# A change to a kernel

A Trainium2 kernel in raw Bass. Each change is traced through the code before it is run; then its result is given, and at the end why.

## The inputs

From the reference program:

~~~python
D_MODEL = 2048
BATCH = 1
SEQ = 256
DEPTH = 1
ATTN_WIDTH = D_MODEL // 2
ATTN_HEAD_DIM = 128
N_ATTN_HEADS = ATTN_WIDTH // ATTN_HEAD_DIM
SSM_WIDTH = D_MODEL - ATTN_WIDTH
SSM_HEAD_DIM = 64
N_SSM_HEADS = SSM_WIDTH // SSM_HEAD_DIM
N_SSM_GROUPS = 2
SSM_HEADS_PER_GROUP = N_SSM_HEADS // N_SSM_GROUPS
D_STATE = 128
SSM_CONV = 4
SSM_CHUNK = 256
SSM_CONV_CH = SSM_WIDTH + 2 * N_SSM_GROUPS * D_STATE
MOBA_BLOCK = 256
MOBA_TOPK = 3
MOBA_Q_CHUNK = 32
REL_BUCKETS = 32
REL_MAX_DIST = 128
FFN_DIM = 5632
FFN_CONV = 3
IN_COLS = 3 * ATTN_WIDTH + 2 * SSM_WIDTH + 2 * N_SSM_GROUPS * D_STATE + N_SSM_HEADS
EPS = 1e-6
GRID_W = 64
MEM_LEN = 256
NA_HEADS = 8
NA_HEAD_DIM = 128
NA_WIDTH = NA_HEADS * NA_HEAD_DIM
NA_ROWS_MAX = 8
NA_COLS = 16
MLA_HEADS = 8
MLA_Q_RANK = 512
MLA_KV_RANK = 256
MLA_NOPE_DIM = 128
MLA_ROPE_DIM = 64
MLA_V_DIM = 128
MLA_QK_DIM = MLA_NOPE_DIM + MLA_ROPE_DIM
MLA_WIDTH = MLA_HEADS * MLA_V_DIM
ROPE_THETA = 10000.0
Q_BLOCK = 128
X_HEADS = 4
def setup_inputs(seed=0):
    out = dict(first_inputs(seed))
    for name, value in second_inputs(seed + 1).items():
        if name != "x":
            out[name + "_2"] = value
    return out
def setup_inputs(seed=0):
    import zlib
    import numpy as np
    out = dict(_drawn_inputs(seed))
    spreads = {}
    factors = {'norm_mix_g': 2.761,
     'conv_ssm_b': 8.0,
     'd_skip': 4.111,
     'ssm_norm_g': 3.47,
     'norm_ffn_g': 3.278,
     'conv_ffn_b': 8.0,
     'ln_mix_2': 2.926,
     'q_norm_2': 8.0,
     'kv_norm_2': 4.916,
     'na_out_norm_2': 5.122,
     'mla_out_norm_2': 5.479,
     'ln_mem_2': 8.0,
     'mem_norm_2': 8.0,
     'ln_ffn_2': 5.037,
     'final_norm_2': 2.789}
    for name, (base, spread) in spreads.items():
        noise = np.random.default_rng([zlib.crc32(name.encode()), seed]).standard_normal(out[name].shape)
        drawn = base * np.exp(spread * noise) if base else spread * noise
        out[name] = __import__('jax').numpy.asarray(drawn.astype(out[name].dtype))
    for name, factor in factors.items():
        out[name] = (out[name] * factor).astype(out[name].dtype)
    return out
~~~

## The kernel

This version passes the check below. Parts that the changes do not touch are left out, as marked.

~~~python
from contextlib import ExitStack
import numpy as np
import concourse.bass as bass
from concourse import mybir
F32 = mybir.dt.float32
F32R = mybir.dt.float32r
I32 = mybir.dt.int32
ALU = mybir.AluOpType
ACT = mybir.ActivationFunctionType
AX_X = mybir.AxisListType.X
P = 128
D = 2048
S = 256
# ... lines 14 to 26 left out
GRID = 64
# ... lines 28 to 40 left out
for _name, _n in GROUPS:
    G0[_name] = _g
    _g += _n
ADA_ORDER = [1, 0, 2, 4, 3, 5]
ADA_PSUM = 7
ADA_RINGS = [(80, [13312, 14336, 8192, 9216]), (112, [13312, 14336, 0, 1024]), (140, [13312, 14336, 10240, 15360]),
             (160, [13312, 14336, 6144, 7168]), (192, [13312, 14336])]
ADA_AT, ADA_TURN, ADA_LAST, ADA_SEM = [], [], [], []
_count, _user, _n = [0] * 4, [None] * 4, 0
for _end, _places in ADA_RINGS:
    for _k in range(_end - _n):
        _i = _k % len(_places)
        _count[_i] += 1
        ADA_AT.append(_places[_i])
        ADA_TURN.append(_count[_i])
        ADA_LAST.append(_user[_i])
        ADA_SEM.append(_i)
        _user[_i] = _n + _k
    _n = _end
ADA_Z, ADA_Q, ADA_X = 80, 112, 140
VEC = [("c", 16), ("b_ada", 96), ("mix_g", 16), ("attn_g", 8), ("ssm_g", 8), ("cs_w", 48),
       ("cs_b", 12), ("dskip", 8), ("ffn_g", 16), ("cf_b", 88), ("cf_w", 264),
       ("fin_g", 16), ("lnmix_g", 16), ("q_g", 4), ("kv_g", 2), ("na_g", 8), ("mla_g", 8),
       ("lnmem_g", 16), ("mem_g", 16), ("lnffn_g", 16), ("dtb", 16), ("alog", 16)]
V0, _v = {}, 0
for _name, _n in VEC:
    V0[_name] = _v
    _v += _n
NVEC = _v
CONST = [("tri", 256), ("after", 128), ("ident", 128), ("cos", 256), ("sin", 256), ("rot", 128), ("fold", 32)]
C0, _c = {}, 0
for _name, _n in CONST:
    C0[_name] = _c
    _c += _n
NCONST = _c
SPLITS = [("mem", 4, 1), ("mix", 4, 1), ("moba", 2, 0), ("mixs", 2, 0), ("moba2", 6, 0), ("lnmix", 4, 1),
          ("qkv", 2, 1), ("na", 8, 0), ("mla", 8, 0), ("lnmem", 4, 1), ("xo", 5, 0), ("lnffn", 4, 1)]
AL0, TMP0, _a, _t = {}, {}, 0, 0
for _name, _n, _ring in SPLITS:
    AL0[_name], TMP0[_name] = _a, _t
    _a += _n
    _t += _n * _ring
def al_before(name):
    return AL0[name]
def moba_at(u):
    return AL0["moba"] + u if u < 2 else AL0["moba2"] + u - 2
def tmp_before(name):
    return TMP0[name]
K0 = {"mem": 0, "mix": 4, "ffn": 8, "lnmix": 12, "qkv": 20, "lnmem": 22, "lnffn": 26}
NORM = {_n: _i + 1 for _i, _n in enumerate(["mem", "mix", "mixs", "moba", "ffn", "lnmix", "qkv", "na", "mla",
                                            "lnmem", "lnffn"])}
def win2_group(g):
    return G0["wc"] + g if g < 2 else G0["wk"] + g
def win2_pair(g, s):
    return G0["wq"] + s if g == 2 else G0["wk"] + 2 * (g - 3) + s
WHOLE = {"wa2": 2, "wb2": 2, "xq": 1, "xo": 1}
def pair_group(name, g, s):
    return G0[name] + WHOLE[name] + 2 * (g - WHOLE[name]) + s
BESIDE2 = {**{_i: [H0["win2"] + 56 + _i] for _i in range(8)},
           8: [H0["uq"], H0["uq"] + 1], 9: [H0["uq"] + 2, H0["uq"] + 3], 10: [H0["uq"] + 4, H0["uq"] + 5],
           11: ["rot", H0["ukv"]], **{_i: [H0["ukv"] + _i - 11] for _i in range(12, 18)},
           18: [H0["wa2"] + 3], 19: [H0["wa2"] + 4], 20: [H0["wa2"] + 5, H0["wa2"] + 6],
           **{_i: [H0["wa2"] + _i - 14] for _i in range(21, 32)}}
def ssm_until(h):
    return H0["qkv"] + 6 + 26 * h // 16
def moba_until(i):
# ... lines 107 to 114 stand in the diff
        if a <= h <= b:
            return n0 + (n1 - n0) * (h - a) // (b - a)
def block_program(nc, stream, ada, xT, memT, vecs, consts, onehot, relb, rpb_dram, fin_row, out, rel_small,
                  rel_dram, k_dram, v_dram):
    ctx = ExitStack()
    with ctx:
        def sb(name, shape, dt=F32):
            return ctx.enter_context(nc.sbuf_tensor(name, shape, dt))
        def sem(name):
            return ctx.enter_context(nc.semaphore(name))
        raw = sb("raw", [P, RAW, TILE])
        w_hi = sb("w_hi", [P, SLOTS, HALF], F32R)
        w_lo = sb("w_lo", [P, SLOTS, HALF], F32R)
        res = sb("res", [P, 16, S])
        a_both = sb("a_both", [P, 16, 2, S], F32R)
        a_hi, a_lo = a_both[:, :, 0, :], a_both[:, :, 1, :]
        arena = sb("arena", [P, 15 * 1024])
        work = sb("work", [P, 4096])
        rstd = sb("rstd", [P, 3 * S])
        vec = sb("vec", [P, NVEC])
        con = sb("con", [P, NCONST])
        ones = sb("ones", [P, P])
        mod = sb("mod", [P, 6, 16])
        small = sb("small", [P, 64])
        stage_v = sb("stage_v", [P, 1024])
        dts = sb("dts", [P, 12, 32])
        folded = sb("folded", [P, 2, 64])
        def region(r, chunks=8, at=0):
            a = r * 2048 + at * S
            return arena[:, a:a + chunks * S].rearrange("p (c t) -> p c t", t=S)
        hidden = arena[:, 0:FC * S].rearrange("p (c t) -> p c t", t=S)
        ada_acc = arena[:, 11264:13312]
        gain_row = arena[:, 11264:13312].rearrange("p (q n) -> p q n", q=4)
        q_r, k_r = region(0), region(1)
        v_r = arena[:, 4096:6144].rearrange("p (t n) -> p t n", t=2)
        xs_r, z_r, bc_r = region(3), region(4), region(5, 4)
        ckv_r, qn_r, kn_r = region(3), region(4), region(5)
        v2_r = arena[:, 12288:14336].rearrange("p (t n) -> p t n", t=2)
        qx_r, kx_r = region(0, 16), region(2, 16)
        vx_r = arena[:, 8192:12288].rearrange("p (t n) -> p t n", t=2)
        tab_hot, tab_rel = arena[0:32, 6144:6656], arena[0:32, 6656:6664]
        sq = work[:, 0:2048].rearrange("p (r n) -> p r n", r=2)
        tmp = work[:, 2048:4096].rearrange("p (r n) -> p r n", r=2)
        bias = work[:, 0:1024].rearrange("p (r n) -> p r n", r=2)
        logit = work[:, 1024:2048].rearrange("p (r n) -> p r n", r=2)
# ... lines 160 to 166 stand in the diff
        tab_row = stage_v[0:8, 0:REL]
        dt_row = stage_v[0:16, REL:REL + S]
        def xtok(t, lo, n):
            half, at = lo // 512, lo % 512
            return stage_v[:, lo:lo + n] if t == 0 else v_r[:, half, 512 + at:512 + at + n]
        scratch = arena[:, 14336:15360]
        row_a, row_b, row_c = rstd[:, 0:S], rstd[:, S:2 * S], rstd[:, 2 * S:3 * S]
        def part(k):
            return stage_v[:, k * S:(k + 1) * S]
        def part2(k):
            return scratch[:, k * S:(k + 1) * S]
        fin_ln = small[:, 48:64]
        fin_sq, fin_v, fin_u, fin_y = small[:, 48:56], small[:, 56:58], small[:, 58:60], small[:, 60:62]
        def res_tok(q):
            return res[:, 4 * q:4 * q + 4, :].rearrange("p (t c) n -> p t (c n)", t=2)
        def turned_quad(q):
            return ps[:, 4 + 2 * (q % 2):6 + 2 * (q % 2), :]
        def tok(i, t):
            return small[:, 40 + 4 * i + t:41 + 4 * i + t]
        def over_chunks(row, n):
            return row.unsqueeze(1).broadcast_to([P, n, S])
        def sq2(k, n=4):
            return sq[:, k % 2, 0:n * S].rearrange("p (c t) -> p c t", t=S)
        def tmp_of(k):
            return tmp[:, k % 2, :].rearrange("p (c t) -> p c t", t=S)
        def head_gain(h):
            return col("na_g", h) if h < 8 else col("mla_g", h - 8)
        def x_out():
            return ps[:, 6:8, :].rearrange("p b (c t) -> p (b c) t", t=S)
        def ffn_pair(p):
            return work[:, 2048 + p % 4 * 512:2560 + p % 4 * 512].rearrange("p (c t) -> p c t", t=S)
        def early(k):
            return arena[:, 10240 + k * S:10240 + (k + 1) * S]
        def ada_part(p):
            return ps[:, 4 + 2 * p:6 + 2 * p, :].rearrange("p b n -> p (b n)")
        def stage(g):
            return arena[:, g * 1024:(g + 1) * 1024]
        s_const, s_vec, first_landed = sem("s_const"), sem("s_vec"), sem("first_landed")
        s_res = [sem(f"s_res{q}") for q in range(4)]
        s_mem = [sem(f"s_mem{q}") for q in range(4)]
        raw_landed = [sem(f"raw_landed{i}") for i in range(RAW)]
        ada_landed = [sem(f"ada_landed{i}") for i in range(4)]
        hi_ready, lo_ready = sem("hi_ready"), sem("lo_ready")
        half_used = sem("half_used")
        evac = [sem("evac0"), sem("evac1")]
        evac_b = sem("evac_b")
        ones_ready = sem("ones_ready")
        ada_used, ada_summed, mod_ready = sem("ada_used"), sem("ada_summed"), sem("mod_ready")
        dve_step = sem("dve_step")
        fold_ready, dts_ready, zsq_ready = sem("fold_ready"), sem("dts_ready"), sem("zsq_ready")
        tmp_ready, ah_ready, al_ready = sem("tmp_ready"), sem("ah_ready"), sem("al_ready")
        hid_ready, hs_ready, hl_ready = sem("hid_ready"), sem("hs_ready"), sem("hl_ready")
        silu_ready = sem("silu_ready")
        scr_stored, rel_landed = sem("scr_stored"), sem("rel_landed")
        rel_ps, rel_row = sem("rel_ps"), sem("rel_row")
        bias_landed = [sem("bias_landed0"), sem("bias_landed1")]
        spill = [sem(f"spill{g}") for g in range(8)]
        reload_done, y_scaled = sem("reload_done"), sem("y_scaled")
        s_ready, max_ready, exp_done, p_ready = (sem("s_ready"), sem("max_ready"),
                                                 sem("exp_done"), sem("p_ready"))
        pt_ready, pt_copied, o_ready, o_evac = (sem("pt_ready"), sem("pt_copied"),
                                                sem("o_ready"), sem("o_evac"))
        c_ready = sem("c_ready")
        dt_exp, dt_done = sem("dt_exp"), sem("dt_done")
        dt_copied, dt_turned = sem("dt_copied"), sem("dt_turned")
        xt_ready, xt_copied, gram_ready, gram_masked = (sem("xt_ready"), sem("xt_copied"),
                                                        sem("gram_ready"), sem("gram_masked"))
        seg_ready, seg_summed, decay_ready, m_ready, y_ready, y_done = (
            sem("seg_ready"), sem("seg_summed"), sem("decay_ready"), sem("m_ready"),
            sem("y_ready"), sem("y_done"))
# ... lines 237 to 260 left out
        def low_sums(g):
            return work[:, 2048 + g % 2 * 1024:3072 + g % 2 * 1024].rearrange("p (c t) -> p c t", t=S)
# ... lines 263 to 266 left out
        def ada_slot(n):
            at = ADA_AT[n] - 15360
            return arena[:, ADA_AT[n]:ADA_AT[n] + 1024] if at < 0 else work[:, 3072 + at:4096 + at]
# ... lines 270 to 277 left out
        def head_state(c):
            return ps[:, 4 + c % 2, 0:S]
# ... lines 280 to 383 left out
        def _(act):
# ... lines 385 to 411 left out
            def operand(name, q, at, free):
# ... lines 413 to 415 left out
                act.copy(a_hi[:, at:at + 4, :], tmp_of(k)).then_inc(ah_ready, 1)
# ... lines 417 to 441 left out
            def head_operand(u, queries, at, gain, free):
# ... lines 443 to 446 left out
                act.activation(a_hi[:, at, :], o, ACT.Copy, scale=gain).then_inc(ah_ready, 1)
# ... lines 448 to 594 left out
            for tt in range(2):
                for hf in range(2):
                    act.wait_ge(xt_ready, 2 * tt + hf + 1)
                    act.copy(xtok(tt, hf * 512, 512), ps[:, 4 + 2 * tt + hf, :]).then_inc(xt_copied, 1)
# ... lines 599 to 609 left out
            act.wait_ge(y_ready, STATE_HEADS)
# ... lines 611 to 925 left out
            def fin2_square(q, t):
                at = 2048 + q % 2 * 1024 + 512 * t
                act.activation(work[:, at:at + 512], res_tok(q)[:, t, :], ACT.Square,
# ... lines 929 to 952 left out
        def _(pe):
# ... lines 954 to 957 left out
            def half_T(h, out4, c0, first, last, chunks=4, i=None, step=0):
# ... lines 959 to 961 left out
                for k in range(2):
                    for f in range(chunks):
                        o, w = out4[:, f, :], cols(k, f)
                        pe.matmul(o, w_hi[:, h % SLOTS, w], a_hi[:, c0 + k, :], start=first and k == 0 and f % 2 == 0,
                                  stop=False, skip_group_check=True)
                        pe.matmul(o, w_hi[:, h % SLOTS, w], a_lo[:, c0 + k, :], start=False, stop=False,
                                  skip_group_check=True)
                wait_half(h, i, step)
                for k in range(2):
                    for f in range(chunks):
                        mm = pe.matmul(out4[:, f, :], w_lo[:, h % SLOTS, cols(k, f)], a_hi[:, c0 + k, :], start=False,
                                       stop=last and k == 1, skip_group_check=True)
                mm.then_inc(half_used, 1)
            def half_chunks(h, g, c0, first, last, chunks_ready):
# ... lines 976 to 978 left out
                for k in range(2):
                    pe.wait_ge(fh_ready, chunks_ready + k)
                    for f in range(4):
                        pe.matmul(acc_two(g)[:, f, 0, :], w_hi[:, h % SLOTS, cols(k, f)], a_hi[:, c0 + k, :],
                                  start=first and k == 0, stop=False, skip_group_check=True)
                    pe.wait_ge(fl_ready, chunks_ready + k)
                    for f in range(4):
                        pe.matmul(acc_two(g)[:, f, 1, :], w_hi[:, h % SLOTS, cols(k, f)], a_lo[:, c0 + k, :],
                                  start=False, stop=last and k == 1, skip_group_check=True)
                wait_half(h)
                for k in range(2):
                    for f in range(4):
                        mm = pe.matmul(acc_two(g)[:, f, 0, :], w_lo[:, h % SLOTS, cols(k, f)], a_hi[:, c0 + k, :],
                                       start=False, stop=last and k == 1, skip_group_check=True)
                mm.then_inc(half_used, 1)
            def two_halves(h, g, c0, first, last, i=None, step=0, turned=0):
                def cols(k, f):
                    return slice(k * 512 + f * P, k * 512 + (f + 1) * P)
                for s in range(2):
                    wait_high(h + s, i, step)
                    for k in range(2):
                        for f in range(4):
                            pe.matmul(acc_two(g + turned)[:, f], w_hi[:, (h + s) % SLOTS, cols(k, f)],
                                      a_both[:, c0 + 2 * s + k], start=first and s == 0 and k == 0, stop=False,
                                      skip_group_check=True)
                for s in range(2):
                    wait_half(h + s, i, step)
                    for k in range(2):
                        for f in range(4):
                            mm = pe.matmul(acc_two(g + turned)[:, f, 0, :], w_lo[:, (h + s) % SLOTS, cols(k, f)],
                                           a_hi[:, c0 + 2 * s + k, :], start=False, stop=last and s == 1 and k == 1,
                                           skip_group_check=True)
                    mm.then_inc(half_used, 1)
            def half_pair(h, G, c0, first, last):
# ... lines 1013 to 1015 left out
                for k in range(4):
                    for f in range(2):
                        pe.matmul(acc_pair(G)[:, f], w_hi[:, h % SLOTS, cols(k, f)], a_both[:, c0 + k],
                                  start=first and k == 0, stop=False, skip_group_check=True)
                wait_half(h)
                for k in range(4):
                    for f in range(2):
                        mm = pe.matmul(acc_pair(G)[:, f, 0, :], w_lo[:, h % SLOTS, cols(k, f)], a_hi[:, c0 + k, :],
                                       start=False, stop=last and k == 3, skip_group_check=True)
                mm.then_inc(half_used, 1)
            def in_pairs(name, n, per, at=0):
# ... lines 1027 to 1030 left out
                half_pair(h, G, at + 4 * step, step == 0, step == per // 2 - 1)
# ... lines 1032 to 1037 left out
            def half_N(h, out2, c0, first, last, i=None, step=0):
                wait_high(h, i, step)
                for k in range(2):
                    for t in range(2):
                        w, a = slice(k * 512, k * 512 + 512), slice(t * P, (t + 1) * P)
                        pe.matmul(out2[:, t, :], a_hi[:, c0 + k, a], w_hi[:, h % SLOTS, w],
                                  start=first and k == 0, stop=False, skip_group_check=True)
                        pe.matmul(out2[:, t, :], a_lo[:, c0 + k, a], w_hi[:, h % SLOTS, w],
                                  start=False, stop=False, skip_group_check=True)
                wait_half(h, i, step)
                for k in range(2):
                    for t in range(2):
                        w, a = slice(k * 512, k * 512 + 512), slice(t * P, (t + 1) * P)
                        mm = pe.matmul(out2[:, t, :], a_hi[:, c0 + k, a], w_lo[:, h % SLOTS, w],
                                       start=False, stop=last and k == 1, skip_group_check=True)
# ... lines 1053 to 1089 left out
            def ada_sum(s, bank=7, at=0):
# ... lines 1091 to 1094 left out
                for r in range(4):
                    mm = pe.matmul(ps[32 * r:32 * r + 32, bank, at:at + 16], const("fold"), blocks[:, r, :],
                                   start=True, stop=True, skip_group_check=True)
                mm.then_inc(ada_summed, 1)
            def row_sums(name, *sums_):
                pe.wait_ge(r_ready, NORM[name])
                for o, parts in sums_:
                    for k, r in enumerate(parts):
                        mm = pe.matmul(o, ones[:, :], r, start=k == 0, stop=k == len(parts) - 1,
                                       skip_group_check=True)
# ... lines 1105 to 1129 left out
                    ada_sum(1)
                if n < 32:
                    half_of("T", "xk", n, al=al_before("mem") if n < 8 else None)
                else:
                    half_of("N", "xv", n - 32)
            groups("T", "xs", 0, 2, al=al_before("mix"))
            G, h = G0["dt"], H0["dt"]
            pe.wait_ge(evac[G % 2], G // 2)
            wait_half(h)
            wait_half(h + 1)
            o = acc_tok(G)[0:16, 0, 0:S]
            for k in range(16):
                w = slice(k * 16, (k + 1) * 16)
                pe.matmul(o, w_hi[:, h % 4, w], a_hi[:, k, :], start=k == 0, stop=False, skip_group_check=True)
                pe.matmul(o, w_hi[:, h % 4, w], a_lo[:, k, :], start=False, stop=False, skip_group_check=True)
                mm = pe.matmul(o, w_lo[:, h % SLOTS, w], a_hi[:, k, :], start=False, stop=k == 15,
                               skip_group_check=True)
            mm.then_inc(half_used, 2)
            def turn_steps():
                pe.wait_ge(dt_copied, 1)
                for t in range(2):
                    mm = pe.transpose(acc_tok(G0["dt"])[:, 1, 16 * t:16 * t + 16], dt_row[:, t * P:(t + 1) * P],
                                      ident[0:16, 0:16])
                mm.then_inc(dt_turned, 1)
            for n in range(24):
                if n == 3:
                    turn_steps()
                if n == 16:
                    ada_sum(2)
                half_of("T", "bz", n)
            def beside(a, b):
                for h in range(a, b):
                    n = h - H0["qkv"]
                    if n < 48:
                        half_of("T" if n < 32 else "N", "qkv", n)
                    else:
                        half_of("T", "wb", n - 48, 4, 8, al_before("mixs") if n < 52 else None)
            hq = H0["qkv"]
            beside(hq, hq + 4)
            pe.wait_ge(silu_ready, 2)
            pe.wait_ge(mod_ready, 3)
            pe.wait_ge(fold_ready, ADA_PSUM)
            for t in range(2):
                for hf in range(2):
                    for c in range(4):
                        mm = pe.transpose(ps[:, 4 + 2 * t + hf, c * P:(c + 1) * P],
                                          xs_r[:, 4 * hf + c, t * P:(t + 1) * P], ident)
                    mm.then_inc(xt_ready, 1)
            beside(hq + 4, hq + 5)
            pe.wait_ge(silu_ready, 3)
            pe.wait_ge(xt_copied, 2)
            for g in range(2):
                pe.matmul(ps[:, 4 + g, 0:S], bc_r[:, g, 0:P], bc_r[:, 2 + g, :], start=True, stop=True,
                          skip_group_check=True)
                pe.matmul(ps[:, 4 + g, S:S + P], bc_r[:, g, P:S], bc_r[:, 2 + g, P:S], start=True,
                          stop=True, skip_group_check=True).then_inc(gram_ready, 1)
            tri, after = const("tri"), const("after")
            def segment(h):
                pe.wait_ge(seg_ready, h + 1)
                if h >= 2:
                    pe.wait_ge(m_ready, h - 1)
                else:
                    pe.wait_ge(xt_copied, 3 + h)
                o = ps[:, 6 + h % 2, :]
                r = seg_in[:, h % 2, :]
                pe.matmul(o[:, 0:S], after, r[:, 0:S], start=True, stop=False, skip_group_check=True)
                pe.matmul(o[:, P:S], ones[:, :], r[:, S:S + P], start=False, stop=True,
# ... lines 1197 to 1215 stand in the diff
                if h + 1 < STATE_HEADS:
                    segment(h + 1)
                beside(ssm_until(h), ssm_until(h + 1))
                if h == 12:
                    pe.wait_ge(mod_ready, 4)
# ... lines 1221 to 1227 stand in the diff
            def scores(u):
                h = u % 8
                if u >= 2:
                    pe.wait_ge(exp_done, u - 1)
                if u == 16:
                    for G in (G0["uq"] + 1, G0["uq"] + 2, G0["ukv"], G0["ukv"] + 1):
                        pe.wait_ge(evac[G % 2], G // 2 + 1)
                    pe.wait_ge(rot_done, 2)
                for qt in range(2):
                    o = ps[:, 4 + u % 2, keys(u, qt)]
                    a = slice(qt * P, (qt + 1) * P)
                    if u < 16:
                        mm = pe.matmul(o, q_r[:, h, a], k_r[:, h, 0:seen(u, qt)], start=True, stop=True,
                                       skip_group_check=True)
                    else:
                        lo = 64 * (h % 2)
                        pe.matmul(o, qn_r[:, h, a], kn_r[:, h, :], start=True, stop=False, skip_group_check=True)
                        mm = pe.matmul(o, ckv_r[lo:lo + 64, h // 2, a], ckv_r[lo:lo + 64, 6, :], start=False,
                                       stop=True, skip_group_check=True)
                mm.then_inc(s_ready, 1)
            def bank_free(u):
                if u >= 2:
                    pe.wait_ge(al_ready, moba_at(u - 2) + 1 if u < 10 else al_before("na") + u - 9)
            def turn(u):
                pe.wait_ge(p_ready, u + 1)
                if u >= 2:
                    pe.wait_ge(pt_copied, u - 1)
                bank_free(u)
                if u < 8:
                    for kt, qt in ((0, 0), (0, 1), (1, 1)):
                        at = keys(u, qt).start + kt * P
                        mm = pe.transpose(ps[:, 6 + u % 2, (kt + qt) * P:(kt + qt + 1) * P], prob[:, u % 2, at:at + P],
                                          ident)
                    mm.then_inc(pt_ready, 1)
                    return
                for kt in range(2):
                    for qt in range(2):
                        mm = pe.transpose(ps[:, 6 + u % 2, kt * S + qt * P:kt * S + (qt + 1) * P],
                                          prob[:, u % 2, qt * S + kt * P:qt * S + (kt + 1) * P], ident)
                mm.then_inc(pt_ready, 1)
            def values(u):
                h = u % 8
                pe.wait_ge(pt_copied, u + 1)
                G = (G0["qkv"] + 4 if u < 8 else win2_group(6) if u < 16 else G0["ukv"] + 2) + h // 4
                pe.wait_ge(evac[G % 2], G // 2 + 1)
                v = v_r if u < 16 else v2_r
                o = ps[:, 6 + u % 2, 0:S]
                for kt in range(2):
                    n = P if u < 8 and kt else S
                    mm = pe.matmul(o[:, S - n:S], v[:, kt, h * P:(h + 1) * P], probT[:, u % 2, kt * S:kt * S + n],
                                   start=kt == 0, stop=kt == 1, skip_group_check=True)
                mm.then_inc(o_ready, 1)
            pe.wait_ge(y_done, 8)
            for g in range(2, 4):
                G = G0["qkv"] + g
                pe.wait_ge(evac[G % 2], G // 2 + 1)
            scores(0)
            beside(hq + 38, moba_until(-1))
            pe.wait_ge(y_scaled, 2)
            for u in range(8):
                if u < 7:
                    scores(u + 1)
                beside(moba_until(2 * u - 1), moba_until(2 * u))
                turn(u)
                beside(moba_until(2 * u), moba_until(2 * u + 1))
                if u:
                    values(u - 1)
# ... lines 1295 to 1305 left out
            for p in range(2):
                for s in range(4):
# ... lines 1308 to 1310 left out
                    for k in range(2):
                        for f in range(2 * p, 2 * p + 2):
                            w = slice(k * 512 + f * P, k * 512 + (f + 1) * P)
                            o, c = acc(G)[:, f, :], 2 * s + k
                            pe.matmul(o, w_hi[:, h % SLOTS, w], a_hi[:, c, :], start=c == 0 and f % 2 == 0, stop=False,
                                      skip_group_check=True)
                            pe.matmul(o, w_hi[:, h % SLOTS, w], a_lo[:, c, :], start=False, stop=False,
                                      skip_group_check=True)
                            mm = pe.matmul(o, w_lo[:, h % SLOTS, w], a_hi[:, c, :], start=False, stop=c == 7,
                                           skip_group_check=True)
# ... lines 1321 to 1327 left out
            for k in range(3):
                pe.matmul(ps[:, 4, 0:S], ones[:, :], early(k), start=k == 0, stop=False, skip_group_check=True)
            for p in range(2):
# ... lines 1331 to 1334 left out
                for j in range(2 * p, 2 * p + 2):
                    mm = pe.matmul(ps[:, 4, 0:S], ones[:, :], sq2(K0["ffn"] + 3)[:, j, :], start=False, stop=j == 3,
                                   skip_group_check=True)
# ... lines 1338 to 1354 left out
            def down(name, hs0):
# ... lines 1356 to 1379 left out
                def last_step(n):
                    pe.wait_ge(hl_ready, hs0 + n + 1)
                    for t in range(2):
                        a = slice(t * P, (t + 1) * P)
                        for s in range(4):
# ... lines 1385 to 1388 left out
                            for k in range(2):
                                w = slice(k * 512, k * 512 + 512)
                                pe.matmul(o, a_hi[:, c0 + k, a], w_hi[:, h % SLOTS, w], start=False, stop=False,
                                          skip_group_check=True)
                                pe.matmul(o, a_lo[:, c0 + k, a], w_hi[:, h % SLOTS, w], start=False, stop=False,
                                          skip_group_check=True)
                                mm = pe.matmul(o, a_hi[:, c0 + k, a], w_lo[:, h % SLOTS, w], start=False,
                                               stop=s % 2 == 1 and k == 1, skip_group_check=True)
# ... lines 1397 to 1444 left out
            def rotate(name, G, chunks):
                pe.wait_ge(evac[G % 2], G // 2)
                for j, c in enumerate(chunks):
                    mm = pe.matmul(acc(G)[:, j, :], const("rot"), ckv_r[:, c, :], start=True, stop=True,
                                   skip_group_check=True)
# ... lines 1450 to 1549 left out
            def scores_x(u):
# ... lines 1551 to 1554 left out
                for qt in range(2):
                    for c in range(4):
                        mm = pe.matmul(ps[:, 4, qt * S:(qt + 1) * S], qx_r[:, 4 * x + c, qt * P:(qt + 1) * P],
                                       kx_r[:, 4 * x + c, :], start=c == 0, stop=c == 3, skip_group_check=True)
# ... lines 1559 to 1567 left out
            def values_x(u):
# ... lines 1569 to 1574 left out
                for c in range(4):
                    for kt in range(2):
                        w = slice((4 * x + c) * P, (4 * x + c + 1) * P)
                        mm = pe.matmul(x_out()[:, c, :], vx_r[:, kt, w], probT[:, u % 2, kt * S:(kt + 1) * S],
                                       start=kt == 0, stop=kt == 1, skip_group_check=True)
# ... lines 1580 to 1634 left out
        def _(dve):
# ... lines 1636 to 1661 left out
            def fold_half(hs, sums):
                s, p = hs // 2, hs % 2
                at = 13312 if hs >= 10 else 12288 if hs == 8 else 11264
                t = arena[:, at:at + 1024]
# ... lines 1666 to 1677 left out
            def ada_mod(s, bank=7, at=0):
                dve.wait_ge(ada_summed, s + 1)
                sl = ADA_ORDER[s]
                dve.tensor_tensor(mod[:, s, :], ps[:, bank, at:at + 16], col("b_ada", 16 * sl, 16), ALU.add)\
# ... lines 1682 to 1714 left out
            def low(name, q, at, src):
                dve.wait_ge(ah_ready, al_before(name) + q + 1)
                dve.tensor_tensor(a_lo[:, at:at + 4, :], src, a_hi[:, at:at + 4, :].bitcast(F32),
                                  ALU.subtract).then_inc(al_ready, 1)
            def low_of_ring(name, q, at):
                low(name, q, at, tmp_of(tmp_before(name) + q))
# ... lines 1721 to 1730 left out
            def pair_rows(dst, G, row, halves):
                dve.wait_ge(half_used, halves)
                hi, lo = acc_pair(G)[:, :, 0, :], acc_pair(G)[:, :, 1, :]
                link(dve.tensor_tensor(dst, hi, over_chunks(row, 2), ALU.mult))
                link(dve.tensor_tensor(lo, lo, over_chunks(row, 2), ALU.mult))
                settle()
                dve.tensor_tensor(dst, lo, dst, ALU.add).then_inc(evac[G % 2], 1)
            def pair_residual(q, s, G, halves, row=None):
                dve.wait_ge(half_used, halves)
                hi, lo = acc_pair(G)[:, :, 0, :], acc_pair(G)[:, :, 1, :]
                r = res[:, 4 * q + 2 * s:4 * q + 2 * s + 2, :]
                if row is not None:
                    link(dve.tensor_tensor(hi, hi, over_chunks(row, 2), ALU.mult))
                    link(dve.tensor_tensor(lo, lo, over_chunks(row, 2), ALU.mult))
# ... lines 1745 to 1747 left out
                dve.tensor_tensor(r, lo, r, ALU.add).then_inc(evac[G % 2], 1)
# ... lines 1749 to 1755 left out
            def front(u):
# ... lines 1757 to 1759 left out
                lo = keys(u, 0).start
                if u < 16:
# ... lines 1762 to 1766 left out
                    link(dve.scalar_tensor_tensor(out=logit[:, u % 2, lo:512], in0=src[:, lo:512], scalar=HD ** -0.5,
                                                  in1=b[:, lo:512], op0=ALU.mult, op1=ALU.add))
                    settle()
                    src = logit[:, u % 2, :]
                if lo:
# ... lines 1772 to 1789 left out
            def head_low(u, at, gain, n):
                dve.wait_ge(ah_ready, n)
                dve.scalar_tensor_tensor(out=a_lo[:, at, :], in0=ps[:, 6 + u % 2, 0:S], scalar=gain,
                                         in1=a_hi[:, at, :].bitcast(F32), op0=ALU.mult, op1=ALU.subtract)\
# ... lines 1794 to 1897 left out
            token_scaled("mix", 3, 4)
            low_of_ring("mix", 2, 8)
            low_of_ring("mix", 3, 12)
            hx, hb, hq, hw, ha = H0["xs"], H0["bz"], H0["qkv"], H0["wb"], H0["wa"]
            def rows_to(h):
                ada_rows(rows_by(h))
            dve.wait_ge(s_const, 16)
            rows_to(hx + 5)
            conv_ssm("xs", 0, 0, 0)
            rows_to(hx + 11)
            conv_ssm("xs", 1, 1, 1)
            G = G0["dt"]
            dve.wait_ge(half_used, H0["dt"] + 2)
            dve.tensor_copy(dt_row, acc_tok(G)[0:16, 0, 0:S]).then_inc(dt_copied, 1)
            rows_to(hb + 3)
            dve.wait_ge(dt_turned, 1)
            for t in range(2):
                ins = dve.tensor_tensor(dts[:, 0, 16 * t:16 * t + 16], acc_tok(G)[:, 1, 16 * t:16 * t + 16],
                                        col("dtb", 0, 16), ALU.add)
            ins.then_inc(evac[G % 2], 1)
            dve.wait_ge(evac[G % 2], G // 2 + 1)
            dve.scalar_tensor_tensor(out=dts[:, 1, :], in0=dts[:, 0, :], scalar=-1.0, in1=dts[:, 0, :],
                                     op0=ALU.mult, op1=ALU.min).then_inc(dt_done, 1)
            rows_to(hb + 5)
            conv_ssm("bz", 0, 2, 0)
            rows_to(hb + 15)
            ada_mod(2)
            e, s_, z2 = dts[:, 2, :], dts[:, 6, :], dts[:, 7, :]
            rec, s_ps, p_, dt_ps = [ps[:, 6, 32 * i:32 * i + 32] for i in range(4)]
            dve.wait_ge(fold_ready, 6)
            dve.wait_ge(dt_exp, 1)
            link(dve.tensor_scalar(s_ps, e, 2.0, None, ALU.add))
            link(dve.tensor_scalar(dts[:, 9, :], dts[:, 0, :], 0.0, None, ALU.max))
            settle()
            link(dve.reciprocal(rec, s_ps))
            settle()
            link(dve.tensor_tensor(s_, rec, e, ALU.mult))
            link(dve.tensor_tensor(s_ps, rec, e, ALU.mult))
            settle()
            link(dve.tensor_tensor(z2, s_ps, s_, ALU.mult))
            settle()
            link(dve.tensor_scalar(p_, z2, 1.0 / 15, None, ALU.mult))
            for k in (13, 11, 9, 7, 5, 3):
                settle()
                link(dve.scalar_tensor_tensor(out=p_, in0=p_, scalar=1.0 / k, in1=z2, op0=ALU.add,
                                              op1=ALU.mult))
            settle()
            link(dve.scalar_tensor_tensor(out=p_, in0=p_, scalar=1.0, in1=s_, op0=ALU.add, op1=ALU.mult))
            settle()
            link(dve.scalar_tensor_tensor(out=dts[:, 10, :], in0=p_, scalar=2.0, in1=dts[:, 9, :],
                                          op0=ALU.mult, op1=ALU.add))
            link(dve.scalar_tensor_tensor(out=dt_ps, in0=p_, scalar=2.0, in1=dts[:, 9, :],
                                          op0=ALU.mult, op1=ALU.add))
            settle()
            for t in range(2):
                ins = dve.scalar_tensor_tensor(out=dts[:, 11, 16 * t:16 * t + 16],
                                               in0=dt_ps[:, 16 * t:16 * t + 16], scalar=-1.0,
                                               in1=dts[:, 3, 0:16], op0=ALU.mult, op1=ALU.mult)
            ins.then_inc(dts_ready, 1)
            dve.wait_ge(dts_ready, 1)
            rows_to(hb + 23)
            tri = const("tri")
            dve.wait_ge(gram_ready, 2)
            for g in range(2):
                dve.tensor_tensor(gram[:, g, 0:S], ps[:, 4 + g, 0:S], tri, ALU.mult)
                ins = dve.tensor_tensor(gram[:, g, S:S + P], ps[:, 4 + g, S:S + P], tri[:, 0:P], ALU.mult)
            ins.then_inc(gram_masked, 1)
# ... lines 1965 to 1974 stand in the diff
            def gate_y(c):
                dve.wait_ge(y_ready, 2 * c + 2)
                o = head_state(c)
                link(dve.scalar_tensor_tensor(out=o, in0=xs_r[:, c, :], scalar=col("dskip", c), in1=o,
                                              op0=ALU.mult, op1=ALU.add))
                settle()
                dve.tensor_tensor(z_r[:, c, :], o, z_r[:, c, :], ALU.mult).then_inc(y_done, 1)
            for h in range(STATE_HEADS):
                mixing(h)
                if h % 2 == 0 and h:
                    gate_y(h // 2 - 1)
                if h == 11:
                    ada_mod(3, 4, S)
                rows_to(ssm_until(h + 1))
            gate_y(7)
            for q in range(2):
                dve.wait_ge(zsq_ready, q + 1)
                link(dve.tensor_reduce(early(q), xs_r[:, 4 * q:4 * q + 4, :].rearrange("p c t -> p t c"), AX_X,
# ... lines 1993 to 1998 stand in the diff
            settle()
            for c in range(8):
                g = c // 4
                ins = dve.scalar_tensor_tensor(out=z_r[:, c, :], in0=z_r[:, c, :], scalar=col("ssm_g", c),
                                               in1=ps[:, 7, g * S:(g + 1) * S], op0=ALU.mult, op1=ALU.mult)
                if c % 4 == 3:
                    ins.then_inc(y_scaled, 1)
            def moba_low(u):
                head_low(u, u, col("attn_g", u), moba_at(u) + 1)
            def mixs_low(q):
                low("mixs", q, 8 + 4 * q, z_r[:, 4 * q:4 * q + 4, :])
            def residual_part(name, q, gate):
                G = G0[name] + q
                residual(q, acc(G), H0[name] + 4 * q + 4, evac[G % 2], gate)
            front(0)
            back(0)
            for u in range(8):
                if u < 7:
                    front(u + 1)
                    back(u + 1)
                if u == 3:
                    mixs_low(0)
                if u == 5:
                    residual_part("wb", 0, 2)
                if u == 7:
                    residual_part("wb", 1, 2)
                rows_to(moba_until(2 * u))
                if u == 3:
                    mixs_low(1)
                if u:
                    moba_low(u - 1)
            moba_low(7)
            dve.wait_ge(al_ready, moba_at(7) + 1)
            ada_rows(151)
            heads_sum(8, q_r, early(0))
            ada_rows(152)
            residual_part("wb", 2, 2)
            ada_rows(154)
            v = ps[:, 5, 0:S]
            means("moba", (v, 1024))
            root(v, ps[:, 5, S:2 * S], row_b)
            dve.engine_nop().then_inc(row_ready, 1)
            residual_part("wb", 3, 2)
            ada_rows(156)
            def wa_out(q, a, b):
                G = G0["wa"] + q
                if q == 3 and a == 0:
                    dve.wait_ge(wa_pair, 1)
                else:
                    dve.wait_ge(half_used, ha + 4 * q + 4)
                for j in range(a, b):
                    o = acc(G)[:, j, :]
                    ins = dve.scalar_tensor_tensor(out=o, in0=o, scalar=mod[:, 2, 4 * q + j:4 * q + j + 1],
                                                   in1=row_b, op0=ALU.mult, op1=ALU.mult)
                link(ins)
                settle()
                return dve.tensor_tensor(res_quad(q)[:, a:b, :], acc(G)[:, a:b, :], res_quad(q)[:, a:b, :], ALU.add)
            for q in range(3):
                G = G0["wa"] + q
                wa_out(q, 0, 4).then_inc(evac[G % 2], 1)
                rows_to(ha + 4 * q + 4)
                if q:
                    add_up(K0["ffn"] + q - 1, early(q - 1))
            add_up(K0["ffn"] + 2, early(2))
            parts_ready(10)
            G = G0["wa"] + 3
            wa_out(3, 0, 2).then_inc(last_res, 1)
# ... lines 2066 to 2480 left out
def _in_pairs(w, first=0, last=None):
    w = [w[:, 512 * g:512 * g + 512] for g in range(w.shape[1] // 512)]
    last = len(w) if last is None else last
    return np.concatenate([_tiles(c, 256, 8) if first <= g < last else _tiles(c) for g, c in enumerate(w)])
# ... lines 2485 to 2496 left out
    after = (p[:, None] > p[None, :]).astype(np.float32)
# ... lines 2498 to 2516 left out
def _near(rpb):
# ... lines 2518 to 2522 left out
    row, at = np.broadcast_arrays(7 + r - 2 * qt - q // GRID, np.clip(15 - c + k, 0, 30))
    return np.where(inside, rpb[:, row, at], np.float32(MASKED)).reshape(NH, P, 512)
# ... lines 2525 to 2584 left out
~~~

## The check

Each version is built for the chip and then run in the instruction-level simulator with its race detector on. The run must end, and the outputs must be finite and agree with the reference within bounds. A version can fail by a data race, a semaphore race, a deadlock, NaN or inf, wrong values, a read of memory that it has not written, or a refusal by the build. The simulator fills memory that was never written with NaN and refuses most reads of bytes that still belong to an earlier tile. The race detector takes semaphore waits and drains, with what follows from them, as order. Queue order serves between TensorE's matmuls and transposes, except in the row-tile case below; on another engine it does not order a compute instruction's write after an earlier compute instruction's read, whatever the distance. It also counts as data races, when nothing orders them, two engines on one PSUM bank and 32-partition quadrant, reads included; two matmuls from different row tiles of one tiling mode into one bank and quadrant; and two Pool instructions in which different Q7 cores both read or both write the same 16 partitions, the cores being counted from each operand's start partition. A wait on an engine's compute instruction covers its earlier compute instructions. Most reads of SBUF or PSUM bytes last written under another tensor's name are refused, padding included.

## Change 1, to the kernel above

~~~diff
--- before.py
+++ after.py
@@ -107,8 +107,8 @@
     if i < 8:
         return H0["qkv"] + 40 + i + 1
     return H0["wb"] + 12 * (i - 7) // 8
-ROW_POINTS = [(-1, 0), (3, 2), (58, 64), (62, 64), (66, 67), (92, 98), (105, 112), (111, 112),
-              (138, 140), (146, 140), (164, 150), (168, 154), (176, 160), (186, 160)]
+ROW_POINTS = [(-1, 0), (3, 2), (58, 64), (62, 64), (66, 68), (69, 72), (75, 82), (92, 102), (103, 112), (111, 112),
+              (128, 130), (135, 136), (138, 136), (140, 137), (146, 138), (164, 150), (168, 154), (176, 160), (186, 160)]
 ADA_BACK = 150
 def rows_by(h):
     for (a, n0), (b, n1) in zip(ROW_POINTS, ROW_POINTS[1:]):
@@ -160,7 +160,7 @@
         prob = work[:, 2048:3072].rearrange("p (r n) -> p r n", r=2)
         probT = work[:, 3072:4096].rearrange("p (r n) -> p r n", r=2)
         conv = work[:, 0:2048].rearrange("p (r c t) -> p r c t", r=2, t=S)
-        mix_m = work[:, 768:1536].rearrange("p (r n) -> p r n", r=2)
+        mix_m = work[:, 0:1536].rearrange("p (r n) -> p r n", r=4)
         seg_in = work[:, 1536:2304].rearrange("p (r n) -> p r n", r=2)
         gram = work[:, 2304:3072].rearrange("p (g n) -> p g n", g=2)
         ps = ctx.enter_context(nc.psum_tensor("ps", [P, 8, 512], F32))
@@ -1197,19 +1197,20 @@
                           skip_group_check=True)
                 pe.matmul(o[:, S:S + P], after, r[:, S:S + P], start=True, stop=True,
                           skip_group_check=True).then_inc(seg_summed, 1)
-            def state_out(h):
-                pe.wait_ge(m_ready, h + 1)
-                c, lo = h // 2, 64 * (h % 2)
-                if h == 0:
+            def state_pair(c):
+                pe.wait_ge(m_ready, 2 * c + 2)
+                if c == 0:
                     pe.wait_ge(xt_copied, 4)
                     pe.wait_ge(gram_masked, 1)
-                if h % 2 == 0 and c >= 2:
+                if c >= 2:
                     pe.wait_ge(y_done, c - 1)
-                o = head_state(c)[lo:lo + 64, :]
-                m = mix_m[:, h % 2, :]
-                pe.matmul(o, xtok(0, h * 64, 64), m[:, 0:S], start=True, stop=False, skip_group_check=True)
-                pe.matmul(o[:, P:S], xtok(1, h * 64, 64), m[:, S:S + P], start=False, stop=True,
-                          skip_group_check=True).then_inc(y_ready, 1)
+                for t, (a, b, at) in enumerate([(0, S, 0), (S, S + P, P)]):
+                    for h in (2 * c, 2 * c + 1):
+                        lo = 64 * (h % 2)
+                        mm = pe.matmul(head_state(c)[lo:lo + 64, at:S], xtok(t, h * 64, 64), mix_m[:, h % 4, a:b],
+                                       start=t == 0, stop=t == 1, skip_group_check=True)
+                        if t == 1:
+                            mm.then_inc(y_ready, 1)
             beside(hq + 5, ssm_until(0))
             segment(0)
             for h in range(STATE_HEADS):
@@ -1221,7 +1222,8 @@
                 if h == 11:
                     pe.wait_ge(y_done, 5)
                     ada_sum(3, 4, S)
-                state_out(h)
+                if h % 2:
+                    state_pair(h // 2)
             beside(ssm_until(STATE_HEADS), hq + 36)
             row_sums("mixs", (ps[:, 6, 0:S], [early(0)]), (ps[:, 6, S:2 * S], [early(1)]))
             beside(hq + 36, hq + 38)
@@ -1965,10 +1967,10 @@
             dve.wait_ge(gram_masked, 1)
             def mixing(h):
                 dve.wait_ge(decay_ready, h + 1)
-                if h >= 2:
-                    dve.wait_ge(y_ready, h - 1)
+                if h >= 4:
+                    dve.wait_ge(y_ready, h - 3)
                 for t, (a, b) in enumerate([(0, S), (S, S + P)]):
-                    ins = dve.scalar_tensor_tensor(out=mix_m[:, h % 2, a:b], in0=ps[:, 6 + h % 2, a:b],
+                    ins = dve.scalar_tensor_tensor(out=mix_m[:, h % 4, a:b], in0=ps[:, 6 + h % 2, a:b],
                                                    scalar=dts[:, 10, 16 * t + h:16 * t + h + 1],
                                                    in1=gram[:, h // 8, a:b], op0=ALU.mult, op1=ALU.mult)
                 ins.then_inc(m_ready, 1)
@@ -1993,6 +1995,7 @@
                                        ALU.add))
             settle()
             dve.engine_nop().then_inc(r_ready, 1)
+            rows_to(140)
             means("mixs", (ps[:, 6, 0:S], 512), (ps[:, 6, S:2 * S], 512))
             root(ps[:, 6, :], ps[:, 7, :], rstd[:, 0:2 * S])
             link(dve.tensor_copy(ps[:, 7, :], rstd[:, 0:2 * S]))
~~~

### Trace

**Step 1. Hunks in order.**
- Hunk 1: `ROW_POINTS` changes how many ada rows DVE has consumed at half h. It touches the ada ring slots in `arena` and `work`.
- Hunk 2: `mix_m` grows from `work[:, 768:1536]`, two slots, to `work[:, 0:1536]`, four slots of 384.
- Hunk 3: `state_out(h)` becomes `state_pair(c)`. It touches banks 4 and 5 and the semaphores m_ready, y_done, y_ready.
- Hunk 4: `state_pair` is called for odd h only.
- Hunk 5: `mixing` waits for `y_ready >= h - 3` from h = 4 and writes slot `h % 4`.
- Hunk 6: a `rows_to(140)` is added after the r_ready nop of "mixs".

**Step 2. Accumulation in `state_pair`.** For c = 0 the order is head 0 t=0 (partitions 0-63, start), head 1 t=0 (64-127, start), head 0 t=1, head 1 t=1. Does the second start clear head 0's bits? The PSUM page of the Trainium skill gives the zero region as the bank times the quadrants written. Head 0 writes quadrants 0-1 and head 1 writes 2-3, so each t=1 matmul adds to its own head. Both contract over 128 partitions, so no two row tiles are involved. Columns `[0:S]` take m `[0:S]` and `[P:S]` take `[S:S+P]`, 128 wide on both sides.

**Step 3. Slot reuse in `mix_m`.** mixing(4) writes slot 0 after y_ready >= 1, raised by head 0's t=1 matmul, the last reader of slot 0. mixing(5) waits for 2, which is head 1's. mixing(15) waits for 12, head 11's, in slot 3. The four slots are ordered.

**Step 4. Can the handshake deadlock?** PE at h = 0: segment(1), halves, no pair. At h = 1: segment(2) waits m_ready >= 1; state_pair(0) waits m_ready >= 2. DVE does mixing(0), mixing(1), mixing(2) without any y_ready wait, then gate_y(0) at h = 2 waits y_ready >= 2, met by pair 0. Middle: PE h = 9 issues pair 4 after m_ready >= 10 and y_done >= 3 (gate_y(2), at DVE h = 6). DVE h = 10 runs gate_y(4) on y_ready >= 10. PE h = 11 waits y_done >= 5, which that gives, then ada_sum(3). Last: pair 7 waits m_ready >= 16 and y_done >= 6 (gate_y(5), DVE h = 12); gate_y(7) waits y_ready >= 16. No cycle appears here.

**Step 5. `ada_sum(3, 4, S)` in bank 4.** Pair 4 is finished and gated by y_done 5, and pair 5 uses bank 5. Pair 6 writes bank 4 at h = 13 after m_ready >= 14; mixing(13) follows `ada_mod(3, 4, S)` on DVE, so that read is covered. The gate_y(4) read is covered by y_done 5.

**Step 6. `work[:, 0:768]`.** It also holds `conv` row 0, `sq`, `bias` slot 0 and half of `bias` slot 1. The last conv readers precede silu_ready 3, which PE waits for before the gram matmuls; DVE waits for gram_ready 2 before mixing, so conv is ordered. The DMA that fills bias for head 0 lies in left-out lines. Whether it waits for the mixes to be read cannot be settled from the print; it stays a possible fault.

**Step 7. Numbers for the row schedule.** The printed loops put "xs" at half 64, dt at 80-81, bz at 82-105 and qkv at 106, if groups follow program order; the constants 105 and 186 in the old table fit this. Thus ssm_until(h) = 112 + 26h//16, and ssm_until(16) = 138. Slice 3 needs 128 rows before `ada_mod(3, 4, S)`, if each slice is 32 rows: rows_to(129) gives 130 + 6·1//7 = 130, and the old table gave 112 + 28·18//27 = 130. That one agrees. At hb+15 = 97 the new count is 106, at least 96. At 105 it is 112, as before.

**Step 8. End of the SSM loop.** The old table had (138, 140): after h = 15 DVE had consumed all rows below 140. The new one has (135, 136), (138, 136): only rows below 136. What lies in the ring then? Rows 112 to 139 use `[13312, 14336, 10240, 15360]`, index (n − 112) % 4. Row 136 is at 13312, 137 at 14336, 138 at arena 10240..11263, and 139 at `work[:, 3072:4096]`.

**Step 9. Who else writes arena 10240?** `early(k)` is `arena[:, 10240 + k * S:...]`. After gate_y(7) DVE runs `tensor_reduce(early(q), ...)` for q = 0, 1, writing 10240..10751. The added `rows_to(140)` comes after these writes and reaches only rows_by(140) = 137, that is row 136. Row 138 is therefore unconsumed when `early(0)` is written.

**Step 10. Does anything order row 138's DMA against that write?** Its slot's previous user is row 134 (`ADA_LAST`), consumed inside the SSM loop (rows_by(134) = 135). The issuing lines are left out, but the slot's landing semaphore concerns DVE only when it consumes row 138. From gate_y(7) to the reduce the printed DVE waits are y_ready, that of `settle()` on `dve_step`, and zsq_ready, none of which comes from that DMA. Could the DMA be held until after `early` has been read? That would need a wait at or ahead of row 138's DMA on the engine that issues it, and the printed constants show ring boundaries only at 80, 112 and 140. Even a landing before the reduce is harmful: it is a DMA write followed by an unordered DVE write over 512 columns of live row data. A landing after it destroys the partial sums PE reads in `row_sums("mixs", ...)`.

**Step 11. When is row 138 read?** rows_by(146) = 138 and rows_to(147) = 138 + 12·1//18 = 138, so row 138 is still waiting at u = 0. At u = 1, rows_to(149) gives 140. By then its first 512 columns have been overwritten, if it landed early. Row 139 in `work[:, 3072:4096]` is likewise `probT`; PE's turn(0) precedes values(0), and the probability copy into probT[0] can run before DVE's u = 1 rows. That is a second clash of the same kind.

**Step 12. Weighing.** The pairing and four-slot mix are sound. The row schedule leaves rows 138 and 139 alive in memory that `early` and `probT` take over. The first meeting is the ada DMA's write of arena 10240 against DVE's `early(0)` reduce, unordered by any printed wait; wrong modulation values would only follow later. The bias DMA against mix slots 0 and 1 is a possible further race. The forecast is a data race.

Verdict before the run: it fails with a data race (chance of passing: 7 in 100).

### Result

The version failed with a data race.

~~~text
RaceCondition: Single-core race (core 0)
WRITE(arena) without proper synchronization with prior op WRITE(arena) that updates ada_landed2 to 560, but this WRITE only waited on ada_landed2 >= 544. The prior op is SDMA packets on HWDGE queue of SP (qSPDynamicHW) engines 0,1,2,3,4,5,6,7,8,9,10,11,12,13,14,15 (#220 on engine 0).
Prior Instruction I-481 :  SP DMACopy wait:S[ada_used]>=135 out=[dt.float32@arena_set+10240:[[15360, 128], [1, 1024]]] in=[dt.float32@ada_set+18087936:[[1024, 128], [1, 1024]]] queue=qSPDynamicHW mode=Copy oob_is_err=True cce_op=AluOpType.bypass single_packet=False ant_dge_precooked=True  update:S[ada_landed2]+=16
Current Instruction I-16574 : DVE TensorReduce wait:S[zsq_ready]>=1 out=[dt.float32@arena_set+10240:[[15360, 128], [1, 256]]] in=[dt.float32@arena_set+6144:[[15360, 128], [1, 256], [256, 4]]] op=AluOpType.add axis=AxisListType.X  update:S[dve_step]++1
~~~

## Trying a fix

Steps 8 to 11 found this: I-481 is row 138's DMA (138 × 131072 = 18087936; 35th landing, 560), while I-16574 rests on row 134's 544. The table must retire rows 138 and 139 by half 138, before `early` and `probT`; point (138, 136) is the fault.

~~~diff
--- before.py
+++ after.py
@@ -109,5 +109,5 @@
     return H0["wb"] + 12 * (i - 7) // 8
 ROW_POINTS = [(-1, 0), (3, 2), (58, 64), (62, 64), (66, 68), (69, 72), (75, 82), (92, 102), (103, 112), (111, 112),
-              (128, 130), (135, 136), (138, 136), (140, 137), (146, 138), (164, 150), (168, 154), (176, 160), (186, 160)]
+              (128, 130), (135, 136), (138, 140), (146, 140), (164, 150), (168, 154), (176, 160), (186, 160)]
 ADA_BACK = 150
 def rows_by(h):
~~~

The last pass of the SSM loop calls `rows_to(138)`, now 140, so DVE waits for both landings before the reduce. The halves 134, 136 and 138 give 135, 137 and 140 rows, as in the passing kernel; the added `rows_to(140)` finds nothing left. The paired heads stay. The main risk is a hidden one: the bias DMA for head 0 may meet mix slots 0 and 1 in `work[:, 0:768]`, since the line that issues it is left out. Chance of passing: 77 in 100.

The patched version passed the check.

The run confirms that restoring `(138, 140)` removes the race; the patched version was not run on a chip. It cures the fault: DVE waits for rows 138 and 139 and finishes with them before the reduce. Given up is the deferral of rows 136 to 139 past the SSM loop, and `rows_to(140)` now consumes nothing. The "must" in the try is too strict: rows 138 and 139 need not be retired by half 138 itself. Moving that call before the `early` reduce, with 140 rows due there, would keep the deferral; no run tested it.

## Why change 1 failed

The deciding rule is in the DMA page of the Trainium skill: data has landed only once the full semaphore increment has arrived, so a wait satisfied by an earlier row says nothing of the next one. Before the change `(138, 140)` made DVE consume rows 138 and 139 before the reduce. A chip would be harmed, because the row or the partial sums in `early` can be overwritten. Wrong values on a chip: not run.

The trace in hindsight. Steps 8 to 10 decided it: the consumed count of 136, row 138 at 10240, and no wait before the reduce.

Step 10 is false in "ring boundaries only at 80, 112 and 140": `ADA_RINGS` also ends rings at 160 and 192. The conclusion stands.

The half numbers in step 7 rested on inferred group positions. Step 6's conv order and its open bias DMA rested on left-out lines; the patched version keeps the four-slot `mix_m` and the simulator reported no race there. Step 11's `probT` clash also rested on unseen lines and was not reported; the patched version lacks it, since row 139 is consumed at half 138.

To carry over. When a table that sets how many DMA-filled slots are consumed by a given point is lowered, list the rows still outstanding at each point where their memory is reused, and check that both the wait for each row's landing and the last read of the row are ordered before the first reuse.
